# A change to a kernel

A Trainium2 kernel in Tile. Each change is traced through the code before it is run; then its result is given, and at the end why.

## The inputs

From the reference program:

~~~python
D_MODEL = 1024
BATCH = 1
SEQ = 512
DEPTH = 1
CHUNK = 64
PLE_DIM = 256
EPS = 1e-6
D_SGU = 1024
SGU_BLOCK = 128
SGU_HEADS = 8
SGU_HEAD_DIM = D_SGU // SGU_HEADS
D_CONV = 1024
CONV_WIDTH = 31
D_POOL = 1024
POOL_WINDOWS = (2, 4, 8, 16)
POOL_GROUPS = len(POOL_WINDOWS)
POOL_GROUP_DIM = D_POOL // POOL_GROUPS
N_BRANCH = 3
D_IN = 2 * D_SGU + 2 * D_CONV + D_POOL + N_BRANCH * D_MODEL
SPLITS = (2 * D_SGU, 2 * D_SGU + 2 * D_CONV, 2 * D_SGU + 2 * D_CONV + D_POOL)
D_FF = -(-8 * D_MODEL // (3 * 256)) * 256
kernel_name = "hybrid_sgu_conformer_pool_block"
_drawn_inputs = setup_inputs
def setup_inputs(seed: int = 0) -> dict:
    key = jax.random.key(seed)
    ks = jax.random.split(key, 32)
    f32 = jnp.float32
    def nrm(k, shape, scale):
        return jax.random.normal(k, shape, f32) * scale
    def gain(k, shape):
        return 1.0 + 0.05 * jax.random.normal(k, shape, f32)
    L = DEPTH
    return {
        "x": nrm(ks[0], (BATCH, SEQ, D_MODEL), 1.0),
        "p": nrm(ks[1], (DEPTH, BATCH, SEQ, PLE_DIM), 1.0),
        "g_mix_pre": gain(ks[2], (L, D_MODEL)),
        "w_in": nrm(ks[3], (L, D_MODEL, D_IN), D_MODEL ** -0.5),
        "w_sgu_s": nrm(ks[4], (L, SGU_HEADS, SGU_BLOCK, SGU_BLOCK), SGU_BLOCK ** -0.5),
        "b_sgu_s": 1.0 + 0.1 * jax.random.normal(ks[5], (L, SGU_HEADS, SGU_BLOCK), f32),
        "g_sgu_v": gain(ks[6], (L, D_SGU)),
        "b_sgu_v": nrm(ks[7], (L, D_SGU), 0.02),
        "w_sgu_out": nrm(ks[8], (L, D_SGU, D_MODEL), D_SGU ** -0.5),
        "w_dw": nrm(ks[9], (L, CONV_WIDTH, 1, D_CONV), CONV_WIDTH ** -0.5),
        "b_dw": nrm(ks[10], (L, D_CONV), 0.02),
        "g_conv_ln": gain(ks[11], (L, D_CONV)),
        "b_conv_ln": nrm(ks[12], (L, D_CONV), 0.02),
        "w_conv_out": nrm(ks[13], (L, D_CONV, D_MODEL), D_CONV ** -0.5),
        "w_pool": nrm(ks[14], (L, POOL_GROUPS, POOL_GROUP_DIM, POOL_GROUP_DIM), POOL_GROUP_DIM ** -0.5),
        "s_pool": 1.0 + 0.1 * jax.random.normal(ks[15], (L, D_POOL), f32),
        "w_pool_out": nrm(ks[16], (L, D_POOL, D_MODEL), D_POOL ** -0.5),
        "w_out": nrm(ks[17], (L, D_MODEL, D_MODEL), D_MODEL ** -0.5),
        "g_mix_post": gain(ks[18], (L, D_MODEL)),
        "g_ffn_pre": gain(ks[19], (L, D_MODEL)),
        "w_ffn_in": nrm(ks[20], (L, D_MODEL, 2 * D_FF), D_MODEL ** -0.5),
        "w_ffn_out": nrm(ks[21], (L, D_FF, D_MODEL), D_FF ** -0.5),
        "g_ffn_post": gain(ks[22], (L, D_MODEL)),
        "w_ple": nrm(ks[23], (L, PLE_DIM, D_MODEL), PLE_DIM ** -0.5),
        "w_ple_gate": nrm(ks[24], (L, D_MODEL, D_MODEL), D_MODEL ** -0.5),
    }
def setup_inputs(seed=0):
    import zlib
    import numpy as np
    out = dict(_drawn_inputs(seed))
    spreads = {}
    factors = {'g_sgu_v': 3.367, 'b_sgu_v': 8.0, 'b_dw': 3.926, 'g_conv_ln': 2.706, 'b_conv_ln': 8.0}
    for name, (base, spread) in spreads.items():
        noise = np.random.default_rng([zlib.crc32(name.encode()), seed]).standard_normal(out[name].shape)
        drawn = base * np.exp(spread * noise) if base else spread * noise
        out[name] = __import__('jax').numpy.asarray(drawn.astype(out[name].dtype))
    for name, factor in factors.items():
        out[name] = (out[name] * factor).astype(out[name].dtype)
    return out
~~~

## The kernel

This version passes the check below.

~~~python
from contextlib import ExitStack, contextmanager
import concourse.bass as bass
import concourse.tile as tile
from concourse import mybir
from concourse._compat import with_exitstack
F32 = mybir.dt.float32
F32R = mybir.dt.float32r
BF16 = mybir.dt.bfloat16
I32 = mybir.dt.int32
AF = mybir.ActivationFunctionType
ALU = mybir.AluOpType
PSUM = bass.MemoryType.PSUM
P = 128
T = 512
H = 256
D = 1024
KT = D // P
NB = T // P
Q = 32
NQ = P // Q
WIDTH = 31
DFF = 2816
FT = DFF // P
EPS = 1e-6
WINDOWS = (2, 4, 8, 16)
GROUPS = (0, 1, 2, 3)
RSQRT_SEED = 1597404670.0
RSQRT_C1, RSQRT_C2, RSQRT_S = 1.50821101, 0.50740908, 0.375 ** 0.2
HALVES = (slice(0, H), slice(H, T))
FULL = slice(0, T)
VECS = (
    "g_mix_pre", "b_dw", "g_conv_ln", "b_conv_ln", "s_pool",
    "g_mix_post", "g_ffn_pre", "g_ffn_post", "b_sgu_s",
)
N_VEC = len(VECS) * KT
N_RAW = 3
N_FIRST = 2 * N_RAW * P
N_WARM = 8
TAPS = (4, 4, 5, 2, 5)
TAPS_U = 4
X_AHEAD = (1, 2, 4, 8, 8, 8, 8, 8)
DMA_K = 5
STAT_K, STAT_A, STAT_H = 3, 14, 7
K_HALF = 3
MIX_CUT = ((0,), (1,))
MIX_SUM = (0, 1)
PLE_STAT = 2
PLE_CUT = {4: (0,), 5: (1,), 6: (2, 3, 4, 5, 6, 7)}
class InOrder:
    def __init__(self, tc):
        self.tc, self.on = tc, False
    def engine(self, engine):
        order = self
        class Engine:
            def __getattr__(self, name):
                op = getattr(engine, name)
                def call(*args, **kw):
                    inst = op(*args, **kw)
                    return order.tc.keep_in_program_order(inst) if order.on else inst
                return call
        return Engine()
    @contextmanager
    def __call__(self, on=True):
        was, self.on = self.on, on
        yield
        self.on = was
@with_exitstack
def hybrid_block(
    ctx: ExitStack,
    tc: tile.TileContext,
    xT, pT, vecs, gb_v, w_first, w_sgu, w_mix, w_pool, w_ffn_in, w_ffn_out, w_ple, w_ple_gate, out,
):
    nc = tc.nc
    order = InOrder(tc)
    dve, act_e = order.engine(nc.vector), order.engine(nc.scalar)
    pe_order = InOrder(tc)
    pe = pe_order.engine(order.engine(nc.tensor))
    dram = ctx.enter_context(tc.tile_pool(name="dram", bufs=KT, space=bass.MemoryType.DRAM))
    const = ctx.enter_context(tc.tile_pool(name="const", bufs=1))
    stream = ctx.enter_context(tc.tile_pool(name="stream", bufs=3))
    wide = ctx.enter_context(tc.tile_pool(name="wide", bufs=2))
    act = ctx.enter_context(tc.tile_pool(name="act", bufs=8))
    tmp = ctx.enter_context(tc.tile_pool(name="tmp", bufs=6))
    stat = ctx.enter_context(tc.tile_pool(name="stat", bufs=2))
    psum = ctx.enter_context(tc.tile_pool(name="psum", bufs=7, space=PSUM))
    def bank(name):
        return psum.tile([P, T], F32, tag="ps", name=name)
    def wide_tile(name):
        return wide.tile([P, KT, T], F32, tag="wide", name=name)
    def slot(tag, name, dt=F32R, shape=(2, T)):
        return act.tile([P, *shape], dt, tag=tag, name=name, bufs=6 if tag == "tm" else 8)
    def t2(name, n=T):
        return tmp.tile([P, n], F32, tag="t2", name=name)
    def row(name):
        return stat.tile([P, T], F32, tag="row", name=name)
    vec = const.tile([P, N_VEC + WIDTH * KT], F32, name="vec")
    x_all = wide_tile("x_all")
    first_all = wide.tile([P, KT * T], F32, tag="wide", name="first_all")
    first_raw = []
    def first_cuts(k):
        return ((0, 2 * P), (2 * P, N_FIRST)) if k == 0 else ((0, N_FIRST),)
    nc.scalar.dma_start(out=vec[:, :N_VEC], in_=vecs[:, :N_VEC])
    x_ahead = 0
    for k in range(KT):
        if k < 5:
            first_raw.append(first_all[:, k * N_FIRST:(k + 1) * N_FIRST])
        else:
            first_raw.append(slot("hn", "first_raw", F32, (D,))[:, :N_FIRST])
        while x_ahead < X_AHEAD[k]:
            nc.sync.dma_start(out=x_all[:, x_ahead], in_=xT[:, x_ahead])
            x_ahead += 1
        for c0, c1 in first_cuts(k):
            nc.sync.dma_start(out=first_raw[k][:, c0:c1], in_=w_first[k][:, c0:c1])
    def col(name, k):
        i = VECS.index(name) * KT + k
        return vec[:, i:i + 1]
    def tap(k, j):
        i = N_VEC + k * WIDTH + j
        return vec[:, i:i + 1]
    mean_mat = const.tile([P, P], F32R, name="mean_mat")
    dve.memset(mean_mat.bitcast(F32), 1.0 / D)
    warm = const.tile([P, 1], F32, name="warm")
    act_e.copy(warm, mean_mat.bitcast(F32)[:, :1])
    warm_up = const.tile([P, T], BF16, name="warm_up")
    dve.memset(warm_up, 0.0)
    ps = psum.tile([P, T], F32, tag="pst", name="ps_warm", bufs=1)
    for n in N_WARM * (T,) + (H,):
        pe.matmul(ps[:, :n], lhsT=warm_up[:, :P], rhs=warm_up[:, :n], start=True, stop=True)
    cnt_i = const.tile([P, WINDOWS[-1]], I32, name="cnt_i")
    nc.gpsimd.iota(cnt_i, pattern=[[1, WINDOWS[-1]]], base=1, channel_multiplier=0)
    rcnt = const.tile([P, WINDOWS[-1]], F32, name="rcnt")
    dve.tensor_copy(rcnt, cnt_i)
    dve.reciprocal(rcnt, rcnt)
    def split(hi, lo, src):
        act_e.copy(hi, src)
        dve.tensor_tensor(out=lo, in0=src, in1=hi, op=ALU.subtract)
    def split_scaled(hi, lo, src, scale):
        act_e.activation(out=hi, in_=src, func=AF.Copy, scale=scale)
        dve.scalar_tensor_tensor(out=lo, in0=src, scalar=scale, in1=hi,
                                       op0=ALU.mult, op1=ALU.subtract)
    def split_dma(hi, lo, src):
        act_e.copy(hi, src)
        act_e.activation(out=lo, in_=src, func=AF.Copy, scale=-1.0)
        nc.gpsimd.dma_start(out=lo, in_=src, accum_op=ALU.add)
    class Weights:
        AHEAD = 2
        def __init__(self):
            self.todo, self.ready, self.split = [], [], split_dma
        def add(self, src, tag=None):
            self.todo.append((src, tag))
        def _next(self):
            src, tag = self.todo.pop(0)
            n = src.shape[1]
            raw = stream.tile([P, D], F32, tag="raw", name="raw")
            nc.sync.dma_start(out=raw[:, :n], in_=src)
            if tag is None:
                hi = stream.tile([P, D], F32R, tag="hi", name="hi")
                lo = stream.tile([P, D], F32R, tag="lo", name="lo")
            else:
                hi = slot(tag, "w_hi", shape=(D,))
                lo = slot(tag, "w_lo", shape=(D,))
            self.split(hi[:, :n], lo[:, :n], raw[:, :n])
            self.ready.append((hi, lo))
        def ahead(self, n):
            while self.todo and len(self.ready) < n:
                self._next()
        def get(self, ahead=AHEAD):
            self.ahead(1)
            got = self.ready.pop(0)
            self.ahead(ahead)
            return got
    weights = Weights()
    def mm3(out, wh, wl, xh, xl, first, last):
        pe.matmul(out, lhsT=wh, rhs=xh, start=first, stop=False)
        pe.matmul(out, lhsT=wh, rhs=xl, start=False, stop=False)
        pe.matmul(out, lhsT=wl, rhs=xh, start=False, stop=last)
    def blk(w, k):
        return w[:, k * P:(k + 1) * P]
    def product(ps, w, acts, hs=FULL, k0=0, last=True, between=None):
        hi, lo = w
        for i, a in enumerate(acts):
            if between and 2 * i == len(acts):
                between()
            mm3(ps[:, hs], blk(hi, i), blk(lo, i), a[:, 0, hs], a[:, 1, hs],
                k0 + i == 0, last and i == len(acts) - 1)
    def product_k_outer(banks, blocks, acts, hs, ks=range(KT), started=False, between=None):
        done = 0
        for k in ks:
            for w, x in ((0, 0), (1, 0), (0, 1)):
                for ps, block in zip(banks, blocks):
                    if between:
                        between(done)
                    done += 1
                    pe.matmul(ps[:, hs], lhsT=blk(block[w], k), rhs=acts[k][:, x, hs],
                              start=k == w == x == 0 and not started,
                              stop=k == len(acts) - 1 and x == 1)
    background = []
    def drain(n):
        for _ in range(min(n, len(background))):
            with order():
                background.pop(0)()
    def rsqrt(y, a, t):
        dve.tensor_scalar(out=y.bitcast(I32), in0=a.bitcast(I32), scalar1=-0.5,
                          scalar2=RSQRT_SEED, op0=ALU.mult, op1=ALU.add)
        dve.tensor_tensor(out=t, in0=y, in1=y, op=ALU.mult)
        dve.scalar_tensor_tensor(out=t, in0=t, scalar=-RSQRT_C2 * RSQRT_S, in1=a,
                                 op0=ALU.mult, op1=ALU.mult)
        dve.scalar_tensor_tensor(out=y, in0=t, scalar=RSQRT_C1 * RSQRT_S, in1=y,
                                 op0=ALU.add, op1=ALU.mult)
        third_order(y, a, t)
    def table_rsqrt(y, a, t):
        table_guess(y, a)
        third_order(y, a, t)
    def table_guess(y, a):
        act_e.activation(out=y, in_=a, func=AF.Abs_reciprocal_sqrt, scale=RSQRT_S ** -2)
    def load_table(func):
        act_e.activation(out=warm, in_=mean_mat.bitcast(F32)[:, :1], func=func)
    def third_order(y, a, t):
        dve.tensor_tensor(out=t, in0=y, in1=y, op=ALU.mult)
        dve.tensor_tensor(out=t, in0=t, in1=a, op=ALU.mult)
        dve.scalar_tensor_tensor(out=t, in0=t, scalar=-10.0 / 3.0 * RSQRT_S ** 2, in1=t,
                                 op0=ALU.add, op1=ALU.mult)
        dve.scalar_tensor_tensor(out=y, in0=t, scalar=5.0 * RSQRT_S ** 4, in1=y,
                                 op0=ALU.add, op1=ALU.mult)
    def channel_mean(sums, halves=None):
        ps = psum.tile([P, T], F32, tag="pst", name="ps_stat", bufs=1)
        ps = ps[:, :sums.shape[1]]
        if halves is None:
            pe.matmul(ps, lhsT=mean_mat.bitcast(F32), rhs=sums, start=True, stop=True)
        else:
            for i, half in enumerate(halves):
                pe.matmul(ps, lhsT=mean_mat, rhs=half, start=i == 0, stop=i == 1)
        return ps
    def split_sums(sums):
        halves = [tmp.tile([P, T], F32R, tag="t2", name="sum_half") for _ in range(2)]
        split(*halves, sums)
        return halves
    def inv_rms(sums, y, halves=None, rsqrt=rsqrt):
        rsqrt(y, channel_mean(sums, halves), t2("rs_t", sums.shape[1]))
    def square(src, name="sq"):
        sq = t2(name, src.shape[1])
        act_e.activation(out=sq, in_=src, func=AF.Square)
        return sq
    def add_square(sums, src, i, engine):
        if i == 0:
            act_e.activation(out=sums, in_=src, func=AF.Square)
        else:
            add_sq(sums, square(src), i, engine)
    def add_sq(sums, sq, i, engine):
        if i == 1:
            dve.scalar_tensor_tensor(out=sums, in0=sq, scalar=EPS * D / P, in1=sums,
                                     op0=ALU.add, op1=ALU.add)
        else:
            engine.tensor_tensor(out=sums, in0=sums, in1=sq, op=ALU.add)
    C_U, C_V, C_A, C_G, C_P, C_M = 0, 8, 16, 24, 32, 40
    S_SGU, S_CONV, S_POOL, S_OUT = 64, 72, 80, 88
    N_HALF = 2
    N_PAIR = 3
    def add_mix(*blocks):
        for b in blocks:
            weights.add(w_mix[b])
    for k in range(N_RAW, KT):
        add_mix(C_A + k, C_G + k)
    add_mix(*range(C_V, C_V + 8))
    weights.add(w_sgu, "tm")
    add_mix(*range(C_U, C_U + 8))
    SGU_LAG = 6
    for n in range(KT + SGU_LAG):
        if n < KT:
            add_mix(C_M + n)
        if n >= SGU_LAG:
            add_mix(S_SGU + n - SGU_LAG)
    for g in GROUPS:
        add_mix(C_P + 2 * g, C_P + 2 * g + 1)
        if 0 < g < GROUPS[-1]:
            weights.add(w_pool[g - 1])
    POOL_LAG = 3
    for n in range(KT + POOL_LAG):
        if n < KT:
            add_mix(C_M + 16 + n)
        if n == 0:
            weights.add(w_pool[GROUPS[-2]])
        if n == POOL_LAG:
            weights.add(w_pool[GROUPS[-1]])
        if n >= POOL_LAG:
            add_mix(S_POOL + n - POOL_LAG)
    add_mix(*range(C_M + 8, C_M + 16))
    add_mix(*range(S_CONV, S_CONV + KT))
    for n in range(KT):
        weights.add(w_mix[S_OUT + n], "tm" if KT - N_HALF <= n < KT - 1 else None)
    for b in range(2 * FT):
        weights.add(w_ffn_in[b], "br" if b < 4 else "tm" if 6 <= b < 9 else None)
    ffn_out_cuts = ((0, 8), (8, 15), (15, 22))
    N_LAST = 3
    def add_out(n, c):
        c0, c1 = ffn_out_cuts[c]
        weights.add(w_ffn_out[n][:, c0 * P:c1 * P])
    for n in range(KT - 2):
        for c in range(3):
            add_out(n, c)
    for n, c in ((KT - 2, 0), (KT - 1, 0), (KT - 2, 1), (KT - 2, 2)):
        add_out(n, c)
    weights.add(pT, "hn")
    weights.add(w_ple[0], "hn")
    add_out(KT - 1, 1)
    add_out(KT - 1, 2)
    weights.add(w_ple[1], "hn")
    for n in range(KT):
        weights.add(w_ple_gate[n], "hn" if n == 0 else None)
    xg = [slot("br", f"xg{k}") for k in range(KT)]
    x_sums = row("x_sums")
    first = []
    for k in range(KT):
        if k < 7:
            pair = [slot("cv" if k < 4 else "tm", "first", shape=(D,)) for _ in range(2)]
        else:
            pair = [stream.tile([P, D], F32R, tag=t, name=t) for t in ("hi", "lo")]
        first.append([w[:, :N_FIRST] for w in pair])
    def x_high(k):
        act_e.activation(out=xg[k][:, 0], in_=x_all[:, k], func=AF.Copy, scale=col("g_mix_pre", k))
    def x_low(k):
        dve.scalar_tensor_tensor(out=xg[k][:, 1], in0=x_all[:, k], scalar=col("g_mix_pre", k),
                                 in1=xg[k][:, 0], op0=ALU.mult, op1=ALU.subtract)
    def w_split(k):
        for c0, c1 in first_cuts(k):
            hi, lo = (w[:, c0:c1] for w in first[k])
            (split_dma if k >= DMA_K else split)(hi, lo, first_raw[k][:, c0:c1])
    def x_square(k):
        add_square(x_sums, x_all[:, k], k, dve)
    h_conv = [slot("cv", f"h_conv{i}", F32) for i in range(4)]
    acc = [slot("cv", f"acc{i}", F32) for i in range(4)]
    def h_of(k):
        return h_conv[k // 2][:, k % 2, :]
    def acc_of(k):
        return acc[k // 2][:, k % 2, :]
    def conv_first(k):
        dve.tensor_scalar(out=acc_of(k), in0=h_of(k), scalar1=tap(k, WIDTH - 1),
                                    scalar2=col("b_dw", k), op0=ALU.mult, op1=ALU.add)
    def conv_tap(k, s):
        dve.scalar_tensor_tensor(
            out=acc_of(k)[:, s:], in0=h_of(k)[:, :T - s], scalar=tap(k, WIDTH - 1 - s),
            in1=acc_of(k)[:, s:], op0=ALU.mult, op1=ALU.add)
    def conv_add(k):
        if k == 1:
            nc.gpsimd.tensor_tensor(out=conv_sum, in0=acc_of(0), in1=acc_of(1), op=ALU.add)
        elif k > 1:
            nc.gpsimd.tensor_tensor(out=conv_sum, in0=conv_sum, in1=acc_of(k), op=ALU.add)
    def queue_conv(k):
        background.append(lambda: conv_first(k))
        for s in range(1, WIDTH):
            background.append(lambda s=s: conv_tap(k, s))
        background.append(lambda: conv_add(k))
    def glu(k, ps_a, ps_g, scale=None):
        sig = t2("sig")
        src = ps_g
        if scale is not None:
            dve.tensor_tensor(out=sig, in0=ps_g, in1=scale, op=ALU.mult)
            src = sig
        act_e.activation(out=sig, in_=src, func=AF.Sigmoid)
        if scale is not None:
            dve.tensor_tensor(out=sig, in0=sig, in1=scale, op=ALU.mult)
        dve.tensor_tensor(out=h_of(k), in0=ps_a, in1=sig, op=ALU.mult)
        queue_conv(k)
    hn = [slot("hn", f"hn{k}") for k in range(KT)]
    x_inv = row("x_inv")
    conv_sum = row("conv_sum")
    banks = [bank("ps_first") for _ in range(2 * N_RAW)]
    def first_product(k, passes, js=range(2 * N_RAW)):
        for w, a in passes:
            for j in js:
                pe.matmul(banks[j], lhsT=blk(first[k][w], j), rhs=xg[k][:, a],
                          start=k == 0 and w == a == 0, stop=k == KT - 1 and w == 1)
    passes = ((0, 0), (0, 1), (1, 0))
    with order():
        (c0, c1), cut = first_cuts(0)
        hi, lo = (w[:, c0:c1] for w in first[0])
        dve.tensor_copy(hi, first_raw[0][:, c0:c1])
        x_high(0)
        dve.tensor_tensor(out=lo, in0=first_raw[0][:, c0:c1], in1=hi, op=ALU.subtract)
        x_low(0)
        hi, lo = (w[:, slice(*cut)] for w in first[0])
        split(hi, lo, first_raw[0][:, slice(*cut)])
        first_product(0, passes, range(c1 // P))
        first_product(0, passes, range(c1 // P, 2 * N_RAW))
        x_square(0)
        x_high(1)
        w_split(1)
        x_low(1)
        x_square(1)
        x_square(2)
        first_product(1, passes)
        x_high(2)
        w_split(2)
        x_low(2)
        for k in range(3, 6):
            x_square(k)
        first_product(2, passes)
        x_high(3)
        w_split(3)
        for k in range(6, KT):
            x_square(k)
        x_low(3)
        for k in (4, 5):
            x_high(k)
            w_split(k)
            if k == 4:
                x_halves = split_sums(x_sums)
            x_low(k)
        first_product(3, passes[:2])
        ps_x = channel_mean(x_sums, x_halves)
        first_product(3, passes[2:])
        for k in range(4, KT):
            if k >= 6:
                x_high(k)
                w_split(k)
        weights.ahead(2)
        weights.split = split
        rsqrt(x_inv, ps_x, t2("rs_t"))
        x_low(6)
        x_low(7)
        low = None
        for i in range(KT):
            t = t2("nrm")
            dve.scalar_tensor_tensor(out=t, in0=x_all[:, i], scalar=col("g_mix_pre", i),
                                     in1=x_inv, op0=ALU.mult, op1=ALU.mult)
            act_e.copy(hn[i][:, 0], t)
            if low:
                low()
            low = lambda i=i, t=t: dve.tensor_tensor(out=hn[i][:, 1], in0=t, in1=hn[i][:, 0],
                                                     op=ALU.subtract)
        low()
        for k in range(4, KT):
            first_product(k, passes)
    nc.sync.dma_start(out=vec[:, N_VEC:], in_=vecs[:, N_VEC:])
    for k in range(N_RAW):
        glu(k, banks[2 * k], banks[2 * k + 1], x_inv)
    for k in range(N_RAW, KT):
        pair = []
        for _ in range(2):
            ps = bank("ps_ag")
            w = weights.get()
            with order():
                product(ps, w, hn)
            pair.append(ps)
            drain(TAPS[0])
        glu(k, *pair)
    def natural(dst, evacuate, taps):
        for c in range(2):
            banks = [bank("ps_nat") for _ in range(NB)]
            for kk in range(4):
                hi, lo = weights.get()
                for b in range(NB):
                    if b == NB // 2:
                        yield c, kk, 0
                    ts = slice(b * P, (b + 1) * P)
                    for j in range(2):
                        k = 2 * kk + j
                        a = hn[k]
                        ws = slice(j * T, (j + 1) * T)
                        pe.matmul(banks[b], lhsT=a[:, 0, ts], rhs=hi[:, ws],
                                         start=k == 0, stop=False)
                        pe.matmul(banks[b], lhsT=a[:, 1, ts], rhs=hi[:, ws],
                                         start=False, stop=False)
                        pe.matmul(banks[b], lhsT=a[:, 0, ts], rhs=lo[:, ws],
                                         start=False, stop=k == KT - 1)
                drain(taps)
                if kk == 3:
                    for b in range(NB):
                        evacuate(dst, b, c, banks[b])
                yield c, kk, 1
    def blocks_of(t):
        return t.rearrange("p a b -> p (a b)").rearrange("p (g n a) -> p n g a", n=NB, a=Q)
    def of_head(t, h):
        return t[:, h]
    def grouped(t):
        return t.rearrange("p (g a) -> p g a", a=Q)
    v_tile = wide_tile("v_all")
    v_all = blocks_of(v_tile)
    v_stats = const.tile([P, NB, 2, 6], F32, name="v_stats")
    def v_gelu(dst, b, c, ps):
        v = dst[:, b, c * T // Q:(c + 1) * T // Q]
        act_e.activation(out=v, in_=grouped(ps), func=AF.Gelu_apprx_tanh)
        dve.bn_stats(out=v_stats[:, b, c, :], in_=v)
    g_bc = slot("tm", "g_bc", F32, (D,))
    nc.sync.dma_start(out=g_bc, in_=gb_v[0:1, :].broadcast_to([P, D]))
    b_bc = slot("tm", "b_bc", F32, (D,))
    nc.sync.dma_start(out=b_bc, in_=gb_v[1:2, :].broadcast_to([P, D]))
    for _ in natural(v_all, v_gelu, TAPS[1]):
        pass
    mv = const.tile([P, NB, 2], F32, name="v_mv")
    for b in range(NB):
        dve.bn_aggr(out=mv[:, b, :], in_=v_stats[:, b])
    v_a = const.tile([P, NB], F32, name="v_a")
    v_y = const.tile([P, NB], F32, name="v_y")
    v_t = const.tile([P, NB], F32, name="v_t")
    dve.tensor_scalar(out=v_a, in0=mv[:, :, 1], scalar1=EPS, scalar2=None, op0=ALU.add)
    rsqrt(v_y, v_a, v_t)
    def v_norm(b):
        dve.tensor_scalar(out=v_all[:, b], in0=v_all[:, b], scalar1=mv[:, b, 0:1],
                                scalar2=v_y[:, b:b + 1], op0=ALU.subtract, op1=ALU.mult)
    def v_gain(b):
        dve.tensor_tensor(out=v_all[:, b], in0=v_all[:, b], in1=grouped(g_bc), op=ALU.mult)
        nc.gpsimd.tensor_tensor(out=v_all[:, b], in0=v_all[:, b], in1=grouped(b_bc), op=ALU.add)
    background[:0] = [lambda f=f, b=b: f(b) for b in range(NB) for f in (v_norm, v_gain)]
    sg_hi, sg_lo = weights.get()
    for w in (sg_hi, sg_lo):
        masked = w.rearrange("p (h i) -> p h i", h=KT)
        dve.memset(masked[64:128, :, 0:64].bitcast(F32), 0.0)
    u_tile = wide_tile("u_all")
    u_all = blocks_of(u_tile)
    def u_gelu(dst, b, c, ps):
        act_e.activation(out=dst[:, b, c * T // Q:(c + 1) * T // Q], in_=grouped(ps),
                         func=AF.Gelu_apprx_tanh)
    sgu_T = [None] * KT
    def mix_head(h):
        cs = slice(h * P, (h + 1) * P)
        vs = slot("tm", "v_split")
        split(vs[:, 0], vs[:, 1], of_head(v_tile, h))
        ps = bank("ps_mix")
        mm3(ps, sg_hi[:, cs], sg_lo[:, cs], vs[:, 0], vs[:, 1], True, True)
        gated, corners = t2("gated"), t2("corners")
        sgu_T[h] = slot("br", f"sgu{h}")
        with order():
            dve.scalar_tensor_tensor(out=gated, in0=ps, scalar=col("b_sgu_s", h),
                                     in1=of_head(u_tile, h), op0=ALU.add, op1=ALU.mult)
            dve.transpose(out=corners, in_=gated)
        home = dram.tile([P, T], F32, name="home")
        for i in range(NQ):
            nc.sync.dma_start(
                out=home[:, i * P:(i + 1) * P].rearrange("(q a) f -> a q f", q=NQ),
                in_=corners[i * Q:(i + 1) * Q].rearrange("a (q f) -> a q f", q=NQ))
        nc.sync.dma_start(out=sgu_T[h][:, 1].bitcast(F32), in_=home)
    def split_head(h):
        hi, lo = sgu_T[h][:, 0], sgu_T[h][:, 1]
        with order():
            act_e.copy(hi, lo.bitcast(F32))
        dve.tensor_tensor(out=lo, in0=lo.bitcast(F32), in1=hi, op=ALU.subtract)
    heads = {(1, 0): ((), (0,)), (1, 1): ((), (1,)), (2, 1): ((), (2,)),
             (3, 0): ((0,), ()), (3, 1): ((1,), (3,))}
    for c, kk, behind in natural(u_all, u_gelu, 0):
        pe_order.on = c == 1 or kk == 3
        done, mixed = heads.get((kk, behind), ((), ())) if c == 1 else ((), ())
        for h in done:
            split_head(h)
        for h in mixed:
            mix_head(h)
        if behind:
            drain(TAPS_U)
    pe_order.on = False
    merged = wide_tile("merged")
    def gate_tile(dst, taps, between=None):
        ps = bank("ps_gate")
        w = weights.get()
        half = KT // 2 if between else KT
        product(ps, w, hn[:half], last=not between)
        if between:
            between()
            product(ps, [h[:, half * P:] for h in w], hn[half:], k0=half)
        act_e.activation(out=dst, in_=ps, func=AF.Sigmoid)
        drain(taps)
    def branch_tile(acts, taps):
        ps = bank("ps_br")
        product(ps, weights.get(), acts)
        drain(taps)
        return ps
    for n in range(KT + SGU_LAG):
        if n < KT:
            gate_tile(merged[:, n, :], TAPS[2])
        if n < SGU_LAG:
            for h in ((), (2,), (3,), (4,), (5, 6), (7,))[n]:
                split_head(h)
            for h in ((4,), (5, 6), (7,), (), (), ())[n]:
                mix_head(h)
        else:
            i = n - SGU_LAG
            ps = branch_tile(sgu_T, TAPS[2])
            gate = merged[:, i, :].rearrange("p (n i b) -> p i n b", n=NB, i=NQ)
            dve.tensor_tensor(out=gate, in0=ps.rearrange("p (i n b) -> p i n b", n=NB, i=NQ),
                              in1=gate, op=ALU.mult)
    z_all = wide_tile("z_all")
    pool_T = [None] * KT
    pooled = [None] * 4
    def pool_windows(gi):
        w = WINDOWS[gi]
        z = z_all[:, 2 * gi:2 * gi + 2, :]
        cur, d = z, 1
        while d < w:
            nxt = slot("tm", "win", F32)
            nc.gpsimd.tensor_tensor(out=nxt[:, :, d:], in0=cur[:, :, d:], in1=cur[:, :, :T - d], op=ALU.add)
            nc.gpsimd.tensor_copy(nxt[:, :, :d], cur[:, :, :d])
            cur, d = nxt, 2 * d
        head = rcnt[:, None, :w].broadcast_to([P, 2, w])
        dve.tensor_tensor(out=cur[:, :, :w], in0=cur[:, :, :w], in1=head, op=ALU.mult)
        dve.tensor_tensor(out=cur[:, :, :w], in0=cur[:, :, :w], in1=z[:, :, :w], op=ALU.subtract)
        dve.scalar_tensor_tensor(out=cur[:, :, w:], in0=cur[:, :, w:], scalar=1.0 / w,
                                       in1=z[:, :, w:], op0=ALU.mult, op1=ALU.subtract)
        hi = slot("tm", "pl_hi")
        lo = slot("tm", "pl_lo")
        split(hi, lo, cur)
        pooled[gi] = hi, lo
    def pool_map(gi):
        wh, wl = weights.get()
        hi, lo = pooled[gi]
        for j in range(2):
            n = 2 * gi + j
            ps = bank("ps_pool")
            for k in range(2):
                s = slice(k * 256 + j * P, k * 256 + (j + 1) * P)
                mm3(ps, wh[:, s], wl[:, s], hi[:, k], lo[:, k], k == 0, k == 1)
            pool_T[n] = slot("br", f"pool{n}")
            split_scaled(pool_T[n][:, 0], pool_T[n][:, 1], ps, col("s_pool", n))
    for g in GROUPS:
        for n in (2 * g, 2 * g + 1):
            ps = bank("ps_z")
            product(ps, weights.get(), hn)
            act_e.copy(z_all[:, n, :], ps)
            drain(TAPS[3])
        pool_windows(g)
        if 0 < g < GROUPS[-1]:
            pool_map(g - 1)
    gates = []
    maps = {0: lambda: pool_map(GROUPS[-2]), POOL_LAG: lambda: pool_map(GROUPS[-1])}
    for n in range(KT + POOL_LAG):
        if n < KT:
            gates.append(t2("gate"))
            gate_tile(gates[n], TAPS[4], maps.get(n))
        if n == KT + POOL_LAG - 1:
            drain(len(background))
            conv_halves = split_sums(conv_sum)
        if n >= POOL_LAG:
            i = n - POOL_LAG
            ps = branch_tile(pool_T, TAPS[4])
            t = t2("br")
            dve.tensor_tensor(out=t, in0=ps, in1=gates[i], op=ALU.mult)
            nc.gpsimd.tensor_tensor(out=merged[:, i, :], in0=merged[:, i, :], in1=t, op=ALU.add)
    ps_mu = channel_mean(conv_sum, conv_halves)
    var_sum = row("var_sum")
    conv_inv = row("conv_inv")
    conv_T = [slot("br", f"conv{k}") for k in range(KT)]
    def ln_center(k):
        dve.tensor_tensor(out=acc_of(k), in0=acc_of(k), in1=ps_mu, op=ALU.subtract)
        add_square(var_sum, acc_of(k), k, dve)
    def ln_out(k):
        a = acc_of(k)
        dve.tensor_tensor(out=a, in0=a, in1=conv_inv, op=ALU.mult)
        act_e.activation(out=a, in_=a, func=AF.Silu, scale=col("g_conv_ln", k), bias=col("b_conv_ln", k))
        split(conv_T[k][:, 0], conv_T[k][:, 1], a)
    for k in range(KT):
        ln_center(k)
    inv_rms(var_sum, conv_inv, split_sums(var_sum))
    for k in range(KT):
        ln_out(k)
    gate_b = wide_tile("gate_b")
    for n in range(KT):
        gate_tile(gate_b[:, n, :], 0)
    mix_T = [slot("hn", f"mix{k}") for k in range(KT)]
    for n in range(KT):
        ps = branch_tile(conv_T, 0)
        t = t2("br")
        dve.tensor_tensor(out=t, in0=ps, in1=gate_b[:, n, :], op=ALU.mult)
        dve.tensor_tensor(out=t, in0=t, in1=merged[:, n, :], op=ALU.add)
        split(mix_T[n][:, 0], mix_T[n][:, 1], t)
    o_all = wide_tile("o_all")
    h_all = wide_tile("h_all")
    for k in range(0, KT, 2):
        nc.sync.dma_start(out=h_all[:, k:k + 2], in_=xT[:, k:k + 2])
    class Residual:
        def __init__(self, o, hs, y, dst, scale):
            self.o, self.hs, self.y, self.dst, self.scale = o, hs, y, dst, scale
            self.low = None
        def tile(self, k, hs=None):
            hs = hs or self.hs
            d, s, h = self.dst[k], self.scale(k), h_all[:, k, hs]
            t = self.o[:, k, hs]
            dve.tensor_tensor(out=t, in0=t, in1=self.y[:, hs], op=ALU.mult)
            self.flush()
            dve.tensor_tensor(out=h, in0=h, in1=t, op=ALU.add)
            act_e.activation(out=d[:, 0, hs], in_=h, func=AF.Copy, scale=s)
            self.low = lambda: dve.scalar_tensor_tensor(
                out=d[:, 1, hs], in0=h, scalar=s, in1=d[:, 0, hs], op0=ALU.mult, op1=ALU.subtract)
        def flush(self):
            if self.low:
                self.low()
            self.low = None
    hg = [slot("cv", f"hg{k}") for k in range(KT)]
    o_sums = row("o_sums")
    h_sums = row("h_sums")
    h_inv = row("h_inv")
    def mix_tile(n, w, hs, between=None):
        ps = bank("ps_o")
        product(ps, w, mix_T, hs, between=between)
        sq = None
        if n == 0:
            act_e.activation(out=o_sums[:, hs], in_=ps[:, hs], func=AF.Square)
        else:
            sq = square(ps[:, hs], "o_sq")
        act_e.activation(out=o_all[:, n, hs], in_=ps[:, hs], func=AF.Copy, scale=col("g_mix_post", n))
        return sq
    def add_mixed(sq, n, hs):
        if n:
            add_sq(o_sums[:, hs], sq, n, dve)
    def ffn_gain(k):
        return col("g_ffn_pre", k)
    def square_h(k, hs):
        sq = o_all[:, k, hs] if k else h_sums[:, hs]
        act_e.activation(out=sq, in_=h_all[:, k, hs], func=AF.Square)
    def add_h(k, hs):
        if k:
            add_sq(h_sums[:, hs], o_all[:, k, hs], k, dve)
    lo_half, hi_half = HALVES
    with order():
        load_table(AF.Abs_reciprocal_sqrt)
        for n in range(KT - N_HALF):
            sq = mix_tile(n, weights.get(2), FULL)
            add_mixed(sq, n, FULL)
            weights.ahead((3, 4, 6, 7, 8, 8)[n])
        late = [weights.get(0) for _ in range(N_HALF)]
        blocks = [weights.get(0) for _ in range(2 * N_PAIR)]
        for i in range(N_HALF):
            n = KT - N_HALF + i
            add_mixed(mix_tile(n, late[i], lo_half), n, lo_half)
        o_inv = t2("o_inv")
        res = Residual(o_all, lo_half, o_inv, hg, ffn_gain)
        sqs = []
        def add_next():
            if sqs:
                add_mixed(*sqs.pop(0), hi_half)
        for i in range(N_HALF):
            n = KT - N_HALF + i
            mean = (lambda: inv_rms(o_sums[:, lo_half], o_inv[:, lo_half],
                                    rsqrt=table_rsqrt)) if i == 0 else None
            sqs.append((mix_tile(n, late[i], hi_half, mean), n))
            for k in MIX_CUT[i]:
                res.tile(k)
                if k in MIX_SUM:
                    add_next()
        banks = [bank("ps_f") for _ in range(2 * N_PAIR)]
        def mean_ahead(done):
            if done == STAT_A:
                ps_o, y, t = channel_mean(o_sums[:, hi_half]), o_inv[:, hi_half], t2("rs_t", H)
                table_guess(y, ps_o)
                res.tile(K_HALF - 1)
                third_order(y, ps_o, t)
        product_k_outer(banks, blocks, hg, lo_half, range(1), between=mean_ahead)
        for k in range(K_HALF):
            res.tile(k, hi_half)
        for k in range(K_HALF, KT):
            res.tile(k, FULL)
            square_h(k - K_HALF, FULL)
            if k > K_HALF:
                add_h(k - K_HALF - 1, FULL)
        res.flush()
        for k in range(KT - K_HALF, KT):
            square_h(k, FULL)
        for k in range(KT - K_HALF - 1, KT):
            add_h(k, FULL)
        h_halves = split_sums(h_sums)
        weights.ahead(2)
        product_k_outer(banks, blocks, hg, lo_half, range(1, K_HALF))
        product_k_outer(banks, blocks, hg, hi_half, range(K_HALF), started=True)
        product_k_outer(banks, blocks, hg, FULL, range(K_HALF, STAT_H))
        inv_rms(h_sums, h_inv, h_halves)
        product_k_outer(banks, blocks, hg, FULL, range(STAT_H, KT))
    f_T = []
    def swiglu(ps_g, ps_u):
        i = len(f_T)
        g = t2("silu")
        dve.tensor_tensor(out=g, in0=ps_g, in1=h_inv, op=ALU.mult)
        act_e.activation(out=g, in_=g, func=AF.Silu)
        f = t2("f")
        dve.tensor_tensor(out=f, in0=ps_u, in1=h_inv, op=ALU.mult)
        dve.tensor_tensor(out=f, in0=f, in1=g, op=ALU.mult)
        d = slot("hn" if i < 8 else "br" if i < 16 else "tm", f"f{i}")
        f_T.append(d)
        split(d[:, 0], d[:, 1], f)
    def ffn_tile(ahead=2):
        ps = bank("ps_f")
        product(ps, weights.get(ahead), hg)
        return ps
    with order():
        pair = [ffn_tile(0)]
        swiglu(banks[0], banks[1])
        pair.append(ffn_tile(1))
        swiglu(banks[2], banks[3])
        weights.ahead(2)
        swiglu(banks[4], banks[5])
        swiglu(*pair)
    for i in range(N_PAIR + 1, FT):
        swiglu(ffn_tile(), ffn_tile())
    o2_all = wide_tile("o2_all")
    h2 = [slot("cv", f"h2_{k}") for k in range(KT)]
    f_sums = row("f_sums")
    def evacuate(ps, n):
        add_square(f_sums, ps, n, dve)
        act_e.activation(out=o2_all[:, n], in_=ps, func=AF.Copy, scale=col("g_ffn_post", n))
    def ffn_out(ps, n, c, w):
        c0, c1 = ffn_out_cuts[c]
        product(ps, w, f_T[c0:c1], FULL, c0, c1 == FT)
    for n in range(KT - 2):
        ps = bank("ps_fo")
        for c in range(3):
            ffn_out(ps, n, c, weights.get())
        evacuate(ps, n)
    ple = [slot("br", f"ple{i}", F32) for i in range(4)]
    def ple_product(n, w, p, hs=FULL, between=None):
        ps = bank("ps_ple")
        for k in range(2):
            s = slice((2 * (n % 4) + k) * P, (2 * (n % 4) + k + 1) * P)
            ts = slice(k * T + hs.start, k * T + hs.stop)
            for i, (a, b) in enumerate(((0, 0), (0, 1), (1, 0))):
                pe.matmul(ps[:, hs], lhsT=w[a][:, s], rhs=p[b][:, ts],
                          start=k == i == 0, stop=k == 1 and i == 2)
                if between and i == 2:
                    between()
                    between = None
        return ps
    def gate_of(ps, hs):
        g = t2("pg", hs.stop - hs.start)
        act_e.activation(out=g, in_=ps[:, hs], func=AF.Sigmoid)
        return g
    def finish(g, n, hs, embedded):
        dve.tensor_tensor(out=g, in0=g, in1=embedded[:, hs], op=ALU.mult)
        dve.tensor_tensor(out=g, in0=g, in1=h_all[:, n, hs], op=ALU.add)
        nc.sync.dma_start(out=out[:, n, hs], in_=g)
    with order():
        load_table(AF.Abs_reciprocal_sqrt)
        ps, ps_last = bank("ps_fo"), bank("ps_fo")
        ffn_out(ps, KT - 2, 0, weights.get(2))
        ffn_out(ps_last, KT - 1, 0, weights.get(1))
        w = weights.get(1)
        ffn_out(ps, KT - 2, 1, w)
        weights.ahead(3)
        w = weights.get(2)
        ffn_out(ps, KT - 2, 2, w)
        p_w, w_ple_0 = weights.get(0), weights.get(0)
        weights.ahead(3)
        evacuate(ps, KT - 2)
        last = [weights.get(0), weights.get(0)]
        weights.ahead(3)
        ffn_out(ps_last, KT - 1, 1, last[0])
        weights.ahead(4)
        ffn_out(ps_last, KT - 1, 2, last[1])
        evacuate(ps_last, KT - 1)
        f_halves = split_sums(f_sums)
        w_ple_1 = weights.get(0)
        blocks = [weights.get(0) for _ in range(N_LAST)]
        f_inv = t2("f_inv")
        res = Residual(o2_all, FULL, f_inv, h2, lambda k: 1.0)
        for n in range(KT - 1):
            ps = ple_product(n, w_ple_1 if n >= 4 else w_ple_0, p_w, FULL,
                             (lambda: inv_rms(f_sums, f_inv, f_halves, table_rsqrt))
                             if n == PLE_STAT else None)
            act_e.copy(ple[n // 2][:, n % 2], ps)
            for k in PLE_CUT.get(n, ()):
                res.tile(k)
        res.flush()
        banks = [bank("ps_pg") for _ in range(N_LAST)]
        product_k_outer(banks, blocks, h2, FULL)
        weights.ahead(2)
        for n in range(N_LAST):
            finish(gate_of(banks[n], FULL), n, FULL, ple[n // 2][:, n % 2])
        for n in range(N_LAST, KT - 1):
            ps = bank("ps_pg")
            product(ps, weights.get(), h2)
            finish(gate_of(ps, FULL), n, FULL, ple[n // 2][:, n % 2])
        ps = bank("ps_pg")
        product(ps, weights.get(), h2)
        gates = [gate_of(ps, hs) for hs in HALVES]
        for g, hs in zip(gates, HALVES):
            finish(g, KT - 1, hs, ple_product(KT - 1, w_ple_1, p_w, hs))
def _blocks(w):
    k, n = w.shape
    return w.reshape(k // P, P, n // P, P).transpose(2, 1, 0, 3).reshape(n // P, P, k)
def _wide_blocks(w):
    return w.reshape(4, 2, P, 2, T).transpose(3, 0, 2, 1, 4).reshape(8, P, D)
def _arrays(x, p, g_mix_pre, w_in, w_sgu_s, b_sgu_s, g_sgu_v, b_sgu_v, w_sgu_out, w_dw, b_dw,
            g_conv_ln, b_conv_ln, w_conv_out, w_pool, s_pool, w_pool_out, w_out, g_mix_post,
            g_ffn_pre, w_ffn_in, w_ffn_out, g_ffn_post, w_ple, w_ple_gate):
    import numpy as np
    def per_channel(a):
        return a.reshape(KT, P).T
    named = {
        "g_mix_pre": g_mix_pre, "b_dw": b_dw, "g_conv_ln": g_conv_ln, "b_conv_ln": b_conv_ln,
        "s_pool": s_pool, "g_mix_post": g_mix_post, "g_ffn_pre": g_ffn_pre,
        "g_ffn_post": g_ffn_post, "b_sgu_s": b_sgu_s,
    }
    taps = w_dw[0, :, 0, :].reshape(WIDTH, KT, P).transpose(2, 1, 0).reshape(P, KT * WIDTH)
    w_in = w_in[0]
    both = w_ffn_in[0].reshape(D, 2, FT, P).transpose(0, 2, 1, 3).reshape(D, 2 * DFF)
    return {
        "xT": x[0].T.reshape(KT, P, T).transpose(1, 0, 2),
        "pT": p[0, 0].T.reshape(2, P, T).transpose(1, 0, 2).reshape(P, 2 * T),
        "vecs": np.concatenate([per_channel(named[n][0]) for n in VECS] + [taps], axis=1),
        "gb_v": np.concatenate([g_sgu_v, b_sgu_v], axis=0),
        "w_first": w_in[:, 2 * D:4 * D].reshape(KT, P, 2, KT, P)[:, :, :, :N_RAW]
        .transpose(0, 1, 3, 2, 4).reshape(KT, P, N_FIRST),
        "w_sgu": w_sgu_s[0].transpose(2, 0, 1).reshape(P, D),
        "w_mix": np.concatenate(
            [_wide_blocks(w_in[:, :D]), _wide_blocks(w_in[:, D:2 * D]), _blocks(w_in[:, 2 * D:])]
            + [_blocks(w[0]) for w in (w_sgu_out, w_conv_out, w_pool_out, w_out)], axis=0),
        "w_pool": w_pool[0].reshape(4, 2, P, 256).transpose(0, 2, 1, 3).reshape(4, P, 512),
        "w_ffn_in": _blocks(both),
        "w_ffn_out": _blocks(w_ffn_out[0]),
        "w_ple": w_ple[0].reshape(2, P, 2, 4, P).transpose(2, 1, 3, 0, 4).reshape(2, P, D),
        "w_ple_gate": _blocks(w_ple_gate[0]),
    }
def kernel(**inputs):
    import numpy as np
    import concourse.bacc as bacc
    from concourse.bass_utils import run_bass_kernel_spmd
    nc = bacc.Bacc("TRN2", target_bir_lowering=False, num_devices=1)
    arrays, args = {}, {}
    for name, a in _arrays(**inputs).items():
        a = np.ascontiguousarray(a)
        arrays[f"in_{name}"] = a
        args[name] = nc.dram_tensor(f"in_{name}", a.shape, mybir.dt.from_np(a.dtype), kind="ExternalInput").ap()
    args["out"] = nc.dram_tensor("out_dram", (P, KT, T), F32, kind="ExternalOutput").ap()
    with tile.TileContext(nc, schedule_with_timeline_sim=True) as tc:
        hybrid_block(tc, **args)
    r = run_bass_kernel_spmd(nc, [arrays], core_ids=[0])
    got = np.asarray(r.results[0]["out_dram"])
    return np.ascontiguousarray(got.transpose(1, 0, 2).reshape(D, T).T).reshape(1, T, D)
~~~

## The check

Each version is built for the chip and then run in the instruction-level simulator with its race detector on. The run must end, and the outputs must be finite and agree with the reference within bounds. A version can fail by a data race, a semaphore race, a deadlock, NaN or inf, wrong values, a read of memory that it has not written, or a refusal by the build. The simulator fills memory that was never written with NaN and refuses most reads of bytes that still belong to an earlier tile. Tile gives a tile its slot at its first write; tiles of one tag take their slots in the order in which the code first writes them, while other ready work may be reordered; a deadlock over slots is found when the kernel is built.

## Change 1, to the kernel above

~~~diff
--- before.py
+++ after.py
@@ -40,7 +40,7 @@
 TAPS_U = 4
 X_AHEAD = (1, 2, 4, 8, 8, 8, 8, 8)
 DMA_K = 5
-STAT_K, STAT_A, STAT_H = 3, 14, 7
+STAT_K, STAT_A, STAT_H = 3, 18, 7
 K_HALF = 3
 MIX_CUT = ((0,), (1,))
 MIX_SUM = (0, 1)
@@ -232,7 +232,12 @@
                 pe.matmul(ps, lhsT=mean_mat, rhs=half, start=i == 0, stop=i == 1)
         return ps
     def split_sums(sums):
-        halves = [tmp.tile([P, T], F32R, tag="t2", name="sum_half") for _ in range(2)]
+        n = sums.shape[1]
+        if n == T:
+            halves = [tmp.tile([P, T], F32R, tag="t2", name="sum_half") for _ in range(2)]
+        else:
+            both = tmp.tile([P, 2, n], F32R, tag="t2", name="sum_half")
+            halves = [both[:, i] for i in range(2)]
         split(*halves, sums)
         return halves
     def inv_rms(sums, y, halves=None, rsqrt=rsqrt):
@@ -721,7 +726,7 @@
             add_mixed(mix_tile(n, late[i], lo_half), n, lo_half)
         o_inv = t2("o_inv")
         res = Residual(o_all, lo_half, o_inv, hg, ffn_gain)
-        sqs = []
+        sqs, hi_halves = [], []
         def add_next():
             if sqs:
                 add_mixed(*sqs.pop(0), hi_half)
@@ -734,10 +739,12 @@
                 res.tile(k)
                 if k in MIX_SUM:
                     add_next()
+                    if not sqs and i:
+                        hi_halves += split_sums(o_sums[:, hi_half])
         banks = [bank("ps_f") for _ in range(2 * N_PAIR)]
         def mean_ahead(done):
             if done == STAT_A:
-                ps_o, y, t = channel_mean(o_sums[:, hi_half]), o_inv[:, hi_half], t2("rs_t", H)
+                ps_o, y, t = channel_mean(o_sums[:, hi_half], hi_halves), o_inv[:, hi_half], t2("rs_t", H)
                 table_guess(y, ps_o)
                 res.tile(K_HALF - 1)
                 third_order(y, ps_o, t)
~~~

### Trace

1. The diff, hunk by hunk.
 - Constants: `STAT_A` goes from 14 to 18; `STAT_K` and `STAT_H` keep their values. `STAT_A` is compared with `done` in `mean_ahead`.
 - `split_sums`: for a width other than T it takes one `[P, 2, n]` F32R tile of tag `t2` and uses its two planes as `halves`; width T keeps two tiles.
 - `sqs, hi_halves = [], []`: a new Python list.
 - In the `MIX_CUT` loop: `split_sums(o_sums[:, hi_half])` when `not sqs and i`, which adds a ScalarE copy, a VectorE subtract and a `t2` slot.
 - `mean_ahead`: `channel_mean(o_sums[:, hi_half], hi_halves)`, so two F32R matmuls into tag `pst` replace one F32 matmul.

2. The new branch of `split_sums`. With n = H = 256, `both` takes 2 * 256 * 4 = 2048 bytes per partition, and a `[P, T]` F32 tile takes 512 * 4 = 2048, so the slot size of tag `t2` is unchanged. `both[:, 0]` and `both[:, 1]` are `[P, 256]` each. `split` runs `act_e.copy(hi, src)` and then the subtract into `lo`; both operands lie in SBUF and each plane is written in full. The other callers (`x_sums`, `conv_sum`, `var_sum`, `h_sums`, `f_sums`) have width 512 and take the old branch. This hunk closes.

3. When does the new split run, and is its source complete? Trip i = 0: n = 6, `sqs` receives `(sq, 6)`; `MIX_CUT[0]` is `(0,)`, k = 0 is in `MIX_SUM`, `add_next()` pops it. `sqs` is then empty but `i` is 0, so nothing is split. Trip i = 1: n = 7 is appended, k = 1 is in `MIX_SUM`, `add_next()` adds tile 7 to `o_sums[:, hi_half]`, and the condition holds. The split runs once. Tiles 0 to 5 were added over FULL, and 6 and 7 over `hi_half`, so all eight squares are in the sum. `hi_halves` holds two views. The list is changed by `+=` in the body of `hybrid_block`, where it is a local, and `mean_ahead` only reads it, so the name resolves.

4. Are the operands of `channel_mean` legal? `ps[:, :256]` is F32 in PSUM, 1024 bytes, within one bank. `mean_mat` is F32R and each half is F32R `[P, 256]`; `start=i == 0, stop=i == 1` opens and closes the group. Were it issued, the result would be the mean over the full column. That leaves the question of whether it is issued at all.

5. Is `done == STAT_A` met? The only call that passes `mean_ahead` is `product_k_outer(banks, blocks, hg, lo_half, range(1), between=mean_ahead)`. Inside, `done = 0`; the loops are `for k in ks` (one trip, k = 0), three `(w, x)` pairs, and `zip(banks, blocks)`. `banks` has `2 * N_PAIR` = 6 entries and `blocks` has 6. Each innermost trip does `between(done)` and then `done += 1`.
 - Pair (0, 0): `done` is passed as 0, 1, 2, 3, 4, 5.
 - Pair (1, 0): 6 to 11.
 - Pair (0, 1): 12 to 17.
 The last call passes 17; `done` becomes 18 only after the last `between`, and nothing calls `between` again. The old value 14 is met in the third pair. The new value 18 is never met.

6. What goes with the body of `mean_ahead`? It contains `table_guess(y, ps_o)` and `third_order(y, ps_o, t)`, with y = `o_inv[:, hi_half]`, and `res.tile(K_HALF - 1)`, which is `res.tile(2)` over `lo_half`. Does another line write `o_inv[:, hi_half]`? The other writer is the lambda `mean`, `inv_rms(o_sums[:, lo_half], o_inv[:, lo_half], rsqrt=table_rsqrt)`, run at i = 0; it writes columns 0 to 255 only. `o_inv = t2("o_inv")` gets no memset. Columns 256 to 511 of `o_inv` therefore have no writer.

7. Who reads them? Directly after the call: `for k in range(K_HALF): res.tile(k, hi_half)`. For k = 0, `Residual.tile` executes `dve.tensor_tensor(out=t, in0=t, in1=self.y[:, hs], op=ALU.mult)` with `hs` = 256:512 and `self.y` = `o_inv`. The read covers exactly the unwritten columns. The slot belongs to tag `t2`, with 6 buffers used many times before (`sig`, `nrm`, `gate`, `br`, `o_sq`), so those bytes hold what an earlier tile left. The check refuses such a read. k = 1, k = 2 and the FULL trips for k = 3 to 7 would read them too.

8. A second unwritten place: `hg[2]` over `lo_half`. `MIX_CUT` ran `res.tile(0)` and `res.tile(1)` on `lo_half`; `res.tile(2)` was in the skipped body. The next loop writes `hg[2]` only over `hi_half`. `product_k_outer(banks, blocks, hg, lo_half, range(1, K_HALF))` then reads `hg[2][:, x, 0:256]` as moving operand for k = 2. Those columns have no writer under that name; the `cv` slot held convolution data before.

9. Could a different kind of fault come first? The `t2` demand falls rather than rises on this path, since `rs_t` and the `pst` tile of `mean_ahead` are never taken. `both` is written and has no reader outside `split`, and nothing waits on such a reader. The added copy and subtract touch only `o_sums` and `both`; Tile tracks their dependences on the add before them. Neither a cycle nor a space growth shows. The arithmetic that would give wrong numbers lies after the read of step 7.

10. Weighing. The skipped callback is certain on every schedule, because it is decided by Python counts while the program is traced: 18 calls numbered 0 to 17 against a trigger of 18. The first consequence is the VectorE multiply of `o_all[:, 0, 256:512]` by `o_inv[:, 256:512]`, which nothing wrote. The `hg[2]` read is later. Any NaN or wrong value would only show after the first of these reads. The forecast is a refusal for reading bytes that were never written under this tile.

Verdict before the run: it reads memory that it has not written, or goes out of bounds (chance of passing: 2 in 100).

### Result

The version read memory that it had not written, or went out of bounds.

~~~text
RuntimeError: Attempt to read data for sbuf tensor o_inv_4193 (id: 533) accessed memory that's potentially conflicting with
  - o_sq_3996 (line 93, id: 503)
~~~

## Trying a fix

Steps 5 to 7 found it. `o_inv_4193` (id 533) is the tile whose columns 256 to 511 never get written; `o_sq_3996` (id 503, line 93) is the earlier `t2` tile still owning those bytes. `STAT_A` = 18 set it off; with `range(1)` in the call that passes `mean_ahead`, the trigger must be at most 17.

~~~diff
--- before.py
+++ after.py
@@ -41,5 +41,5 @@
 X_AHEAD = (1, 2, 4, 8, 8, 8, 8, 8)
 DMA_K = 5
-STAT_K, STAT_A, STAT_H = 3, 18, 7
+STAT_K, STAT_A, STAT_H = 3, 17, 7
 K_HALF = 3
 MIX_CUT = ((0,), (1,))
~~~

The last `between` passes 17, so `mean_ahead` now fills `o_inv` over `hi_half` and `hg[2]` over `lo_half` before their readers. The mean still comes later than at 14, from the split halves. The newly live F32R matmuls are the risk; `o_inv`, `both` and `rs_t` need three of six `t2` slots, the squares before them are already consumed, and `pst` is free. A pass is likely. Chance of passing: 92 in 100.

The patched version passed the check.

The pass confirms the cause and that the callback is traced again: `done` = 17 is the last call. The patch cures the fault, since `o_inv` and `hg[2]` get their missing writes. It gives up one step of the move, 17 for 18, and keeps the split mean; the patched version was not run on a chip. The `split_sums` hunk was not tested alone. The value 18 itself would need a call of `between(done)` that passes 18, such as one more call after the last matmul of `product_k_outer`; that was not tried.

## Why change 1 failed

The rule is the check's own: most reads of bytes that still belong to an earlier tile are refused, and this VectorE multiply is such a read. By the code, the body guarded by `done == STAT_A` is traced only if a call passes that value. Before the change 14 lay among the counts 0 to 17, which protected both writes. A chip would be harmed by the code's own logic (not run): it would multiply by leftover squares and also read unwritten `hg[2]` columns.

The trace in hindsight. The forecast was right, by the real cause. Step 5 decided it; steps 6 and 7 followed it to the reader, and step 7 listed `o_sq` among the earlier users of the tag.

Step 9 is false in "The `t2` demand falls rather than rises on this path": `both` adds one `t2` allocation and the skipped `rs_t` removes one, so the number of allocations is unchanged; the `pst` tile belongs to another tag.

The second fault of step 8, the unwritten `lo_half` of `hg[2]`, is absent from the patched version, since the callback runs there before the k = 2 product. The result settles that the `o_inv` read is refused; no run shows the `hg[2]` read.

To carry over. When a change moves a trigger constant compared by equality with a loop counter, or changes which values the loop passes, check that the trigger is among the values passed. If it is not, list every write that lives only in the callback and its readers.
